# A change to a kernel

A Trainium2 kernel in raw Bass. Each change is traced through the code before it is run; then its result is given, and at the end why.

## The inputs

From the reference program:

~~~python
D_MODEL = 1024
BATCH = 1
SEQ = 1024
DEPTH = 2
GRID_W = 64
CTX_LEN = 256
ROPE_THETA = 10000.0
Q_BLOCK = 128
EPS = 1e-6
HALF_WIDTH = D_MODEL // 2
A_HEAD_DIM = 64
A_HEADS = HALF_WIDTH // A_HEAD_DIM
A_KV_HEADS = 2
A_WIDTH = A_HEADS * A_HEAD_DIM
A_KV_WIDTH = A_KV_HEADS * A_HEAD_DIM
B_HEAD_DIM = 128
B_HEADS = HALF_WIDTH // B_HEAD_DIM
B_WIDTH = B_HEADS * B_HEAD_DIM
B_CONV = 3
B_CHUNK = 128
IN_EVEN = A_WIDTH + 2 * A_KV_WIDTH + 4 * B_WIDTH + 4 * B_HEADS
MIX_EVEN = A_WIDTH + B_WIDTH
C_HEAD_DIM = 64
C_V_DIM = 2 * C_HEAD_DIM
C_HEADS = HALF_WIDTH // C_V_DIM
C_WIDTH = C_HEADS * C_V_DIM
D_HEADS = 4
D_Q_LORA = 256
D_KV_LORA = 128
D_NOPE = 64
D_ROPE = 32
D_V_DIM = HALF_WIDTH // D_HEADS
D_WIDTH = D_HEADS * D_V_DIM
IN_ODD = 3 * C_WIDTH + D_Q_LORA + D_KV_LORA + D_ROPE
MIX_ODD = C_WIDTH + D_WIDTH
N_EXPERTS = 32
N_GROUPS = 4
TOP_K = 2
D_EXPERT = 512
MOE_BLOCK = 128
kernel_name = "hybrid_gqa_mlstm_diffattn_mla_moe_prefix_dit"
~~~

The reference program's inputs, by name, type and shape:

~~~text
x: float32 [1, 1024, 1024]
c: float32 [1, 1024]
ctx: float32 [1, 256, 1024]
c_ctx: float32 [1024]
w_ada: float32 [2, 1024, 6144]
b_ada: float32 [2, 6144]
g_mix: float32 [2, 1024]
g_ffn: float32 [2, 1024]
e_w_in: float32 [1, 1024, 2832]
e_w_out: float32 [1, 1024, 1024]
e_g_q: float32 [1, 64]
e_g_k: float32 [1, 64]
e_conv_w: float32 [1, 3, 1024]
e_conv_b: float32 [1, 1024]
e_b_gates: float32 [1, 16]
e_g_h: float32 [1, 512]
o_w_in: float32 [1, 1024, 1952]
o_w_out: float32 [1, 1024, 1024]
o_g_qc: float32 [1, 64]
o_g_kc: float32 [1, 64]
o_lam: float32 [1, 4, 64]
o_g_sub: float32 [1, 128]
o_g_cq: float32 [1, 256]
o_w_uq: float32 [1, 256, 384]
o_g_ckv: float32 [1, 128]
o_w_ukv: float32 [1, 128, 768]
o_g_qd: float32 [1, 96]
o_g_kd: float32 [1, 96]
w_router: float32 [1024, 32]
b_router: float32 [32]
w1: float32 [2, 32, 1024, 512]
w3: float32 [2, 32, 1024, 512]
w2: float32 [2, 32, 512, 1024]
~~~

## The kernel

This version passes the check below. Parts that the changes do not touch are left out, as marked.

~~~python
import math
from contextlib import ExitStack
import numpy as np
import concourse.bass as bass
from concourse import mybir
F32 = mybir.dt.float32
I32 = mybir.dt.int32
U32 = mybir.dt.uint32
F32R = mybir.dt.float32r
ALU = mybir.AluOpType
ACT = mybir.ActivationFunctionType
AX = mybir.AxisListType
P = 128
D = 1024
KD = D // P
SEQ, CTX = 1024, 256
T = SEQ + CTX
NT, NTC = T // P, CTX // P
NTL = NT - NTC
# ... lines 20 to 22 left out
AH, AD, AKV = 8, 64, 2
BH, BD = 4, 128
AW, AKW, BW = AH * AD, AKV * AD, BH * BD
IN_EVEN = AW + 2 * AKW + 4 * BW + 4 * BH
# ... lines 27 to 32 left out
NE, NG, DE = 32, 4, 512
# ... lines 34 to 42 left out
FIXED = 2
# ... lines 44 to 49 left out
class Count:
# ... lines 51 to 59 left out
    def turn(self, i, per):
        if i is None:
            return
        self.start = self.base + self.k if not hasattr(self, "start") or self.start is None else self.start
        self.base, self.k, self.per = self.start + i * per, 0, per
    def turned(self, turns):
        assert self.k == self.per, (self.k, self.per)
        self.base, self.k, self.start = self.start + turns * self.per, 0, None
# ... lines 68 to 71 left out
def rstd(dve, c, out, v, s1, s2):
    def own():
        dve.wait_ge(*c.now())
    def weighed(to, y):
        if v.shape[1] == 1:
            dve.tensor_scalar(to, y, y, v, ALU.mult, ALU.mult).then_inc(*c.up())
        else:
            dve.tensor_tensor(to, y, y, ALU.mult).then_inc(*c.up())
            own()
            dve.tensor_tensor(to, to, v, ALU.mult).then_inc(*c.up())
# ... lines 82 to 99 left out
EARLY = 2 * D // 512
# ... lines 101 to 114 left out
def ada_load(eng, A, q, dst, done):
    layer, col = q // (NCHUNK // 2), q % (NCHUNK // 2) * 512
    eng.dma_start(dst, A["w_ada"][layer, :, col:col + 512].rearrange("(k p) n -> p k n", p=P)).then_inc(done, 16)
# ... lines 118 to 123 left out
W_QKV, W_GATES, W_Z, W_V = 0, AW + 2 * AKW, AW + 2 * AKW + 4 * BH, AW + 2 * AKW + 4 * BH + 2 * BW
W_COLUMNS = ((W_QKV, (0, AW + 2 * AKW), 0), (W_GATES, (IN_EVEN - 4 * BH, IN_EVEN), 0),
             (W_V, (AW + 2 * AKW + 2 * BW, IN_EVEN - 4 * BH), 1), (W_Z, (AW + 2 * AKW, AW + 2 * AKW + 2 * BW), 2))
def modulation(nc, g, A, L):
    with nc.cleanup_on_exit():
        last = nc.alloc_sbuf_tensor("wa_last", [P, KD * 512], F32)
# ... lines 130 to 141 left out
        turned, tanh_done, silu_done, picked = (nc.alloc_semaphore(n) for n in ("turned", "tanh_done", "silu_done", "picked"))
        x_sq = nc.alloc_semaphore("mod_x_sq")
        mod_mm, row_out, mod_turned = (nc.alloc_semaphore("mod_" + n) for n in ("mm", "row_out", "turned"))
        c = Count(nc, "dve_step")
        with nc.Block() as block:
# ... lines 147 to 160 left out
            def _(pe):
# ... lines 162 to 164 left out
                pe.transpose(ps_cols[:, 128:128 + COLS_B], rows_b[:, :], g.ident[0:COLS_B, 0:COLS_B]).then_inc(turned, 1)
                pe.wait_ge(silu_done, 1)
                pe.wait_ge(picked, 1)
                def turn(q):
                    pe.wait_ge(row_out, q + 1)
                    ada_turn(pe, L, ps_mt, 4 * q, mrow[:, q % 2, :], mod_turned)
                for q in range(EARLY):
# ... lines 172 to 175 left out
                    if q:
                        turn(q - 1)
                turn(EARLY - 1)
# ... lines 179 to 199 left out
            def _(dve):
                dve.memset(L.cs[:, :, :], 0.0).then_inc(*c.up())
                dve.wait_ge(turned, 1)
# ... lines 203 to 243 left out
def rope_pairs(dve, c, S, x3, out3, cos, sin):
    a, b = S.ra[:, 0:x3.shape[1], 0:cos.shape[2]], S.rb[:, 0:x3.shape[1], 0:cos.shape[2]]
    for first, second, op, at in ((cos, sin, ALU.subtract, 0), (sin, cos, ALU.add, 1)):
        dve.wait_ge(*c.now())
        dve.tensor_tensor(a, x3[:, :, 0::2], first, ALU.mult).then_inc(*c.up())
# ... lines 249 to 252 left out
def walk_tiles(eng, tile, c=None, per=0):
    tile(0, 0)
    tile(0, 1)
    with eng.Fori(0, PAIRS - 2) as j:
        if c:
            c.turn(j, per)
        tile(j + 1, 0)
        tile(j + 1, 1)
    if c:
        c.turned(PAIRS - 2)
    tile(PAIRS - 1, 0)
    tile(PAIRS - 1, 1)
def place_of(i, h):
    final = isinstance(i, int) and i == PAIRS - 1
    first = isinstance(i, int) and i == 0 and h == 0
    return first, final, final and h == 1, (i, 0) if h else (i - 1, 1), (i + 1, 0) if h else (i, 1)
def is_tile(i, h, n):
    return isinstance(i, int) and i * 2 + h == n
def modulation_of(g, layer, i, h, k):
    kind = 1 if isinstance(i, int) and i == 0 else 0
    return g.gain[:, layer, 0, k:k + 1, kind], g.mod[:, layer * 48 + V_SH1 * KD + k:layer * 48 + V_SH1 * KD + k + 1, kind]
def even_project(nc, g, A, L):
    QK = AW + AKW
    Z0, V0 = W_Z, W_V
    with nc.cleanup_on_exit():
# ... lines 278 to 296 left out
        def s(name):
            return nc.alloc_semaphore("ep_" + name)
# ... lines 299 to 314 left out
        with nc.Block() as block:
            @block.sync
            def _(sp):
# ... lines 318 to 342 left out
                assert (2 * SUMMED - 1) // 3 + 1 == NTL - 1
# ... lines 344 to 357 left out
            def _(pe):
                pe.sem_inc(qt_done, 1)
                def transposes(i, h):
                    pe.wait_ge(xh_ready, i * 2 + h + 1)
                    if not isinstance(i, int) or i > 0:
# ... lines 363 to 391 left out
                def turn_qk(i, h):
# ... lines 393 to 395 left out
                    to = h
                    if place_of(i, h)[2]:
                        to = 0
# ... lines 399 to 403 left out
                    for j in range(4):
                        pe.transpose(ps_ab[:, to, 0, j * P:(j + 1) * P], qkr[:, j * P:(j + 1) * P], g.ident)
                    pe.transpose(ps_ab[:, to, 1, 0:P], qkr[:, AW:AW + P], g.ident).then_inc(qt_done, 1)
                def tile(i, h):
                    first, final, last, before, after = place_of(i, h)
                    rows(i, h, (0, 1))
                    if not first:
# ... lines 411 to 424 left out
            def _(act):
                act.sem_inc(r_act, 3)
                def squares(i, h):
                    act.wait_ge(x_in[h], i * 16 + 16)
                    if not isinstance(i, int) or i > 0:
# ... lines 430 to 433 left out
                def modulate(i, h):
                    act.wait_ge(t_done, i * 4 + 2 * h + 2)
                    for k in range(8):
                        gain, shift = modulation_of(g, 0, i, h, k)
                        m = act.activation(hT[:, h, k, :], ps_ab[:, h, k // 4, (k % 4) * P:(k % 4 + 1) * P], ACT.Identity, scale=gain, bias=shift)
# ... lines 439 to 453 left out
                def channels_out(i, h, halves=(0, 1)):
# ... lines 455 to 457 left out
                    for half in halves:
                        act.wait_ge(z_done, i * 4 + 2 * h + half + 1)
                        for cc in range(4 * half, 4 * half + 4):
                            m = act.activation(L.zT[:, cc, bass.ds(i * 256 + h * P, P)], ps_ab[:, h, half, (cc % 4) * P:(cc % 4) * P + P], ACT.Identity,
                                               scale=L.halfw[:, cc + 8:cc + 9], bias=L.halfw[:, cc + 24:cc + 25])
# ... lines 463 to 478 left out
                act.sem_inc(vo_out, 16)
                act.sem_inc(qk_ready, 1)
                def tile(i, h):
                    first, final, last, before, after = place_of(i, h)
                    rows_out(i, h)
                    if not first:
# ... lines 485 to 499 left out
                act.sem_inc(x_sq, 2)
# ... lines 501 to 506 left out
            def _(dve):
                dve.sem_inc(r_dve, 1)
# ... lines 509 to 514 left out
                def rows_out(i, h):
# ... lines 516 to 518 left out
                    dve.tensor_tensor(L.gates[:, bass.ds(i * 2 + h, 1), :], ps_r[:, 1, 2 * AKW:2 * AKW + 4 * BH].unsqueeze(1),
                                      g.bc["e_b_gates"].unsqueeze(1), ALU.add).then_inc(r_dve, 1)
                def norm_rope(i, h):
# ... lines 522 to 532 left out
                    dve.sem_inc(qk_ready, 1)
# ... lines 534 to 562 left out
                def summed(u):
# ... lines 564 to 567 left out
                    for k in range(4 * half, 4 * half + 4):
                        for kind in range(2):
                            by, to = L.cs[:, k, kind:kind + 1], acc[n % 2][kind]
                            if k == 0:
                                m = dve.tensor_scalar(to, slabs[:, k, :], by, None, ALU.mult)
                            else:
                                dve.wait_ge(*c.but(1))
                                m = dve.scalar_tensor_tensor(out=to, in0=slabs[:, k, :], scalar=by, in1=to, op0=ALU.mult, op1=ALU.add)
                            m.then_inc(*c.up())
                    dve.wait_ge(*c.now())
                    dve.sem_inc(slab_used[half], 1)
# ... lines 579 to 581 left out
                def tile(i, h):
                    first, final, last, before, after = place_of(i, h)
# ... lines 584 to 587 left out
                    if not first:
# ... lines 589 to 607 left out
                dve.sem_inc(xh_ready, 2)
# ... lines 609 to 614 left out
def even_mlstm(nc, g, A, L):
    NC = 64
    def s(name):
        return nc.alloc_semaphore("ml_" + name)
    with nc.cleanup_on_exit():
# ... lines 620 to 622 left out
        cur = nc.alloc_sbuf_tensor("ml_cur", [P, 4, 4, BH], F32)
# ... lines 624 to 627 left out
        arena = nc.alloc_sbuf_tensor("ml_arena", [P, 4 * T], F32)
        spare = nc.alloc_sbuf_tensor("ml_spare", [P, 4 * 2 * BH * P], F32)
        bc = [room[:, 2 * n * BH * P:2 * (n + 1) * BH * P].rearrange("p (n f) -> p n f", n=2) for room in (spare, arena) for n in range(2)]
        row_dram = nc.dram_tensor("ml_rows", (2, 2, NC, P), F32, kind="Internal").ap()
        staging = nc.alloc_sbuf_tensor("ml_staging", [P, 4, 4, BH, P], F32)
        qs, ks, qa, tm = (staging[:, :, n, :, :] for n in range(4))
        RAW = (EARLY + SUMMED, LAST[0])
        units = [("whole", q) for q in range(*RAW)] + [("sums", 0, 4), ("sums", 4, 8), ("sums", 8, SUMMED)]
        LATE = len(units)
        VV, HW = 4 * BH * (P + 4), 2 * BH * P
        third = nc.alloc_sbuf_tensor("ml_third", [P, VV + 2 * HW], F32)
        tb = [L.hb[:, 2 * n:2 * n + 2, :].rearrange("p t n -> p (t n)").rearrange("p (a n) -> p a n", n=2 * P) for n in range(2)]
        vv = third[:, 0:VV].rearrange("p (b h e) -> p b h e", b=4, h=BH)
        sw, kg = (third[:, VV + n * HW:VV + (n + 1) * HW].rearrange("p (d h t) -> p d h t", d=2, h=BH) for n in range(2))
        wa = [staging[:, 2 * n:2 * n + 2, :, :, :].rearrange("p a b h t -> p (a b h t)").rearrange("p (k n) -> p k n", n=512) for n in (0, 1)]
        wa.append(arena[:, 0:KD * 512].rearrange("p (k n) -> p k n", n=512))
        wa.append(third[:, 0:KD * 512].rearrange("p (k n) -> p k n", n=512))
        wa.append(spare[:, 2 * 2 * BH * P:2 * 2 * BH * P + KD // 2 * 512].rearrange("p (k n) -> p k n", n=512))
        ARENA, THIRD = 3, 4
        assert LATE == 5
        wt = nc.alloc_sbuf_tensor("ml_wt", [P, 2, BH, P], F32)
        mrow = wt[:, :, :, :].rearrange("p d h t -> p d (h t)")
        C = nc.alloc_sbuf_tensor("ml_C", [P, 2, BH, P + 4], F32)
        dn = nc.alloc_sbuf_tensor("ml_dn", [P, 3, BH], F32)
        ps_s = nc.alloc_psum_tensor("ml_ps_s", [P, 2, 512], F32)
# ... lines 653 to 664 left out
        staged, s_done, k_done, n_done, c_done = s("staged"), s("s_done"), s("k_done"), s("n_done"), s("c_done")
        w_ready, sw_ready, kg_ready, h_out, c_out = (s("w_ready"), s("sw_ready"), s("kg_ready"), s("h_out"),
                                                              s("c_out"))
        def place(ps, h):
            return ps[:, 0, h * 129:(h + 1) * 129] if h < 3 else ps[:, 1, 0:129]
        def sums(d, h):
# ... lines 671 to 685 stand in the diff
                def load(n):
                    unit = units[n]
                    if unit[0] == "sums":
                        _, a, b = unit
# ... lines 690 to 694 left out
                def rows_in(b, step):
                    d, row = b % 2, step * 4 + 4 * (b // 2)
                    for n in range(2):
                        src = row_dram[n, d:d + 1, bass.ds(row, BH), :].rearrange("d r t -> d (r t)")
                        sp.dma_start(bc[b][:, n, :], src.to_broadcast([P, BH * P])).then_inc(loaded[b], 16)
                def values_in(b, tiles):
# ... lines 701 to 707 stand in the diff
                        sp.wait_ge(ada_mm, THIRD)
                        values_in(0, tiles)
                        values_in(1, tiles)
                        sp.wait_ge(ada_mm, ARENA)
                        rows_in(2, step)
                        rows_in(3, step)
                        values_in(2, tiles)
                        values_in(3, tiles)
# ... lines 716 to 725 stand in the diff
                pool.memset(m_row[:, :, :], 0.0).then_inc(blank, 1)
                pool.memset(sel[:, :, :], 0.0).then_inc(blank, 1)
                pool.wait_ge(blank, 3)
                for kind in range(2):
# ... lines 730 to 733 left out
                pool.sem_inc(staged, 20)
                pool.wait_ge(z_out, 2)
                pool.memset(L.hb[:, 0:4, :], 0.0).then_inc(cleared, 1)
                pool.wait_ge(tabs_ready, 1)
                def body(it, step, tiles):
# ... lines 739 to 758 stand in the diff
                def product(n):
                    pe.wait_ge(ada_in[n], 16)
                    if n >= 2:
                        pe.wait_ge(ada_row, n - 1)
# ... lines 763 to 769 left out
                def turn(n):
                    pe.wait_ge(ada_row, n + 1)
                    if units[n][0] == "sums":
                        _, a, b = units[n]
                        each = g.ident[0:32 * (b - a), 0:32 * (b - a)].rearrange("p (j w) -> p j w", w=32)[:, :, 0:2]
                        for m in range(4):
                            at = 8 * a + m * 2 * (b - a)
                            mm = pe.matmul(ps_n[:, 0, at:at + 2 * (b - a)], mrow[0:32 * (b - a), n % 2, m * P:(m + 1) * P], each, start=True, stop=True)
                        mm.then_inc(ada_turned, 1)
                    else:
                        ada_turn(pe, L, ps_n[:, 0, :], 4 * (units[n][1] - EARLY), mrow[:, n % 2, :], ada_turned)
                pe.wait_ge(lf_ready, 1)
                pe.matmul(ps_s[:, 0, 0:NC], g.consts[:, 2 * P:3 * P], lf[:, 0:NC], start=True, stop=True)
                pe.matmul(ps_s[:, 1, 0:NC], g.consts[:, 3 * P:4 * P], lf[:, NC:2 * NC], start=True, stop=True)
# ... lines 784 to 799 left out
                pe.matmul(ps_s[:, 0, 0:P], g.ident[:, P - 1:P].to_broadcast([P, P]), ai_col, start=True, stop=True)
                pe.matmul(ps_s[:, 1, 0:P], g.ident[:, 0:1].to_broadcast([P, P]), ai_col, start=True, stop=True).then_inc(gp, 1)
                for n in range(2, LATE):
                    turn(n - 2)
                    product(n)
# ... lines 805 to 812 stand in the diff
                def keys(u, b):
                    pe.wait_ge(kg_ready, u + 2)
                    for h in range(BH):
                        mm = pe.transpose(ps_k[:, 0, h * P:(h + 1) * P], ks[:, b, h, :], g.ident)
                    mm.then_inc(k_done, 1)
# ... lines 818 to 824 stand in the diff
                        pe.wait_ge(vv_in[b], it * 16 + 16)
                        pe.wait_ge(h_out, u + 1)
                        pe.wait_ge(c_out, u + 3)
                        for h in range(BH):
                            pe.matmul(sums(d, h), sw[:, d, h, :], vv[:, b, h, 0:129], start=True, stop=False)
                            mm = pe.matmul(sums(d, h), qa[:, b, h, :], C[:, d, h, 0:129], start=False, stop=True)
                        mm.then_inc(n_done, 1)
                        if more:
                            keys(u + 1, (b + 1) % 4)
                        pe.wait_ge(kg_ready, u + 3)
                        pe.wait_ge(c_out, u + 4)
                        for h in range(BH):
                            mm = pe.matmul(place(ps_c, h), kg[:, d, h, :], vv[:, b, h, 0:129], start=True, stop=True)
                        mm.then_inc(c_done, 1)
# ... lines 839 to 845 stand in the diff
                act.sem_inc(kg_ready, 2)
                def ada_out(n):
                    act.wait_ge(ada_mm, n + 1)
                    if n >= 2:
                        act.wait_ge(ada_turned, n - 1)
# ... lines 851 to 854 left out
                act.activation(a_col, bcum, ACT.Exp, scale=-1.0).then_inc(gate_exp, 1)
                act.wait_ge(gate_exp, 1)
                act.activation(g_col, a_col, ACT.Ln, bias=g.ones[:, 0:1]).then_inc(gate_ln, 1)
# ... lines 858 to 862 left out
                act.activation(ai_row, mx_row, ACT.Exp, scale=-1.0, bias=m_col[:, 1:2]).then_inc(ga, 1)
                act.activation(g_row, a_row, ACT.Exp, bias=m_col[:, 2:3]).then_inc(ga, 1)
# ... lines 865 to 869 left out
                act.activation(em_col, em_col, ACT.Exp, scale=-1.0).then_inc(ga, 1)
                for n in range(2, LATE):
                    ada_out(n)
                act.wait_ge(tabs_ready, 1)
                act.wait_ge(ada_turned, LATE)
# ... lines 875 to 891 stand in the diff
                    dve.wait_ge(*c.now())
                def gated(cc):
                    dve.wait_ge(t_out, cc + 1)
                    z = L.zT[:, 4 * cc:4 * cc + 4, T - 2 * P:T]
                    dve.scalar_tensor_tensor(out=z, in0=tb[cc], scalar=1.0, in1=z, op0=ALU.add, op1=ALU.mult).then_inc(z_out, 1)
# ... lines 897 to 899 left out
                for dst, at in ((ig, 0), (dec, 4)):
                    v = [dst[:, d * NC:d * NC + 40].rearrange("p (s h) -> p s h", h=BH) for d in range(2)]
# ... lines 902 to 915 left out
                dve.sem_inc(joined, 1)
# ... lines 917 to 919 left out
                dve.tensor_copy(bcum[:, 0:NC], ps_s[:, 0, 0:NC]).then_inc(*c.up())
                dve.tensor_copy(bcum[:, NC:2 * NC], ps_s[:, 1, 0:NC]).then_inc(*c.up())
# ... lines 922 to 937 left out
                dve.sem_inc(gd, 1)
# ... lines 939 to 947 left out
                dve.sem_inc(gd, 1)
# ... lines 949 to 956 left out
                dve.tensor_copy(dec[:, 0:NC], ps_s[:, 0, 0:NC]).then_inc(*c.up())
                dve.tensor_copy(dec[:, NC:P], ps_s[:, 1, NC:P]).then_inc(*c.up())
                own()
                dve.wait_ge(ga, 3)
                dve.sem_inc(tabs_ready, 1)
                dve.sem_inc(sw_ready, 2)
                dve.sem_inc(n_done, 2)
                dve.sem_inc(h_out, 2)
                dve.sem_inc(c_out, 4)
                dve.wait_ge(ada_turned, LATE)
                for _, a, b in units[2:]:
                    to = slice(4 * (EARLY + a), 4 * (EARLY + b))
                    dve.tensor_tensor(g.mod[:, to, :].rearrange("p (j m) w -> p j m w", m=4), ps_n[:, 0, 8 * a:8 * b].rearrange("p (m j w) -> p j m w", m=4, w=2),
                                      L.ba[:, to].rearrange("p (j m) -> p j m", m=4).unsqueeze(3).to_broadcast([P, b - a, 4, 2]), ALU.add).then_inc(ada_done, 1)
                to = slice(4 * RAW[0], 4 * RAW[1])
                dve.tensor_tensor(g.mod[:, to, :], ps_n[:, 0, 8 * SUMMED:8 * (RAW[1] - EARLY)].rearrange("p (a w) -> p a w", w=2),
                                  L.ba[:, to].unsqueeze(2).to_broadcast([P, to.stop - to.start, 2]), ALU.add).then_inc(ada_done, 1)
                own()
                dve.wait_ge(ada_done, 4)
                for layer, n in ((0, 1), (1, 0)):
                    ada_gain(dve, g, layer, n).then_inc(*c.up())
                dve.memset(vv[:, :, :, P:P + 4], 1.0).then_inc(*c.up())
# ... lines 979 to 995 stand in the diff
                        three = three.rearrange("p (h e) -> p h e", e=129)[:, :, 128]
                        for to, of in ((slice(0, 3), three), (slice(3, 4), fourth)):
                            dve.scalar_tensor_tensor(out=dn[:, 0, to], in0=of, scalar=-1.0, in1=cur[:, b, 2, to], op0=ALU.mult, op1=ALU.max).then_inc(*c.up())
                        own()
                        for to, of in ((slice(0, 3), three), (slice(3, 4), fourth)):
                            dve.scalar_tensor_tensor(out=dn[:, 2, to], in0=of, scalar=1.0, in1=dn[:, 0, to], op0=ALU.mult, op1=ALU.max).then_inc(*c.up())
                        own()
                        dve.reciprocal(dn[:, 1, :], dn[:, 2, :]).then_inc(*c.up())
                        own()
                        for h in range(BH):
                            o = L.hb[:, bass.ds(tile, 1), h * P:(h + 1) * P]
                            w = dve.scalar_tensor_tensor(out=o, in0=sums(d, h)[:, 0:P].unsqueeze(1), scalar=dn[:, 1, h:h + 1], in1=o, op0=ALU.mult, op1=ALU.add)
                        w.then_inc(h_out, 1)
                        dve.wait_ge(c_done, u + 5)
                        for h in range(BH):
# ... lines 1011 to 1020 stand in the diff
    pairs = [(t, j) for t in tiles for j in range(NJ)]
    ntiles = lambda t: NTC if t < NTC else NT
    SCALE = AD ** -0.5
    def chunks_of(t):
        keys = ntiles(t) * P
# ... lines 1026 to 1052 left out
    def s(name):
        return nc.alloc_semaphore("ea_" + name)
    with nc.cleanup_on_exit():
# ... lines 1056 to 1058 left out
        mins = nc.alloc_sbuf_tensor("ea_mins", [P, 3, AKV, 4], F32)
        sums = nc.alloc_sbuf_tensor("ea_sums", [P, 2, AH], F32)
# ... lines 1061 to 1064 left out
        ps_s = nc.alloc_psum_tensor("ea_ps_s", [P, 2, AKV, 512], F32)
# ... lines 1066 to 1068 left out
        s_done, s_out, m_ready, e_done = s("s_done"), s("s_out"), s("m_ready"), s("e_done")
# ... lines 1070 to 1072 left out
        def turned(eng, group):
            who, value = turn_of[group]
            eng.wait_ge(t_act if who == "act" else t_dve, value)
# ... lines 1076 to 1078 left out
        with nc.Block() as block:
# ... lines 1080 to 1095 left out
            def _(pool):
                for n, (j, k) in enumerate(slabs):
                    pool.wait_ge(slab_in[n % 4], 16 * (n // 4 + 1))
                    w = pool.tensor_scalar(slab[:, n % 4, :], slab[:, n % 4, :], g.cs[:, k, 0:1], None, ALU.mult)
                    if k == 0:
                        w.then_inc(slab_added, 1)
                        pool.sem_inc(slab_scaled, 1)
# ... lines 1103 to 1108 left out
            def _(pe):
                def scores(n, ci):
# ... lines 1111 to 1115 left out
                    for kv in range(AKV):
                        rows = slice(AD * kv, AD * kv + AD)
                        pe.matmul(ps_s[:, k % 2, kv, 0:b - a], L.qT[rows, j, t * P:(t + 1) * P], L.kT[rows, a:b],
                                  start=True, stop=True).then_inc(s_done, 1)
                def turn(n, i):
                    t, j = pairs[n]
                    group = group_of[n, i]
                    if i == 0:
                        pe.wait_ge(e_done, 2 * n + 2)
                    if group >= BANKS:
                        turned(pe, group - BANKS)
                    for m in range(4):
                        kt, kv = 2 * i + m // 2, m % 2
                        mm = pe.transpose(ps_t[:, group % BANKS, m * P:(m + 1) * P], sx[n % 3][:, kv, kt * P:(kt + 1) * P], g.ident)
                    mm.then_inc(t_done, 1)
                def spread(t):
                    group = r_group[t]
                    pe.wait_ge(inv_ready, t + 1)
                    turned(pe, group - BANKS)
# ... lines 1135 to 1154 left out
                for n, (t, j) in enumerate(pairs):
# ... lines 1156 to 1159 left out
                    for i in range(min(groups, FIRST)):
                        turn(n, i)
# ... lines 1162 to 1168 left out
                    for i in range(FIRST, groups):
                        turn(n, i)
# ... lines 1171 to 1174 left out
            def _(act):
                def exps(n):
# ... lines 1177 to 1180 left out
                    for kv in range(AKV):
                        act.wait_ge(m_ready, 2 * n + kv + 1)
                        act.activation(sx[n % 3][:, kv, 0:keys], sx[n % 3][:, kv, 0:keys], ACT.Exp, scale=-1.0,
                                       bias=mins[:, n % 3, kv, 3:4], accum_out=sums[:, t % 2, kv * NJ + j:kv * NJ + j + 1]).then_inc(e_done, 1)
# ... lines 1185 to 1212 left out
            def _(dve):
                def own():
                    dve.wait_ge(*c.now())
                def scores_out(n, ci):
# ... lines 1217 to 1221 left out
                    for kv in range(AKV):
                        dve.wait_ge(s_done, 2 * k + kv + 1)
                        dve.tensor_scalar(sx[n % 3][:, kv, a:b], ps_s[:, k % 2, kv, 0:b - a], -SCALE, BIG, ALU.mult, ALU.min,
# ... lines 1225 to 1269 left out
def mix_out(nc, g, A, layer, M, R):
    tag = f"mo{layer}_"
    HW = 512
    def s(name):
        return nc.alloc_semaphore(tag + name)
# ... lines 1275 to 1281 left out
    NH = 1 if M.turned else 2
    with nc.cleanup_on_exit():
# ... lines 1284 to 1296 left out
        sums = nc.alloc_sbuf_tensor(tag + "sums", [P, len(M.late), 512], F32) if M.late else None
# ... lines 1298 to 1319 left out
        with nc.Block() as block:
            @block.sync
            def _(sp):
                if M.gate is not None:
                    sp.dma_start(M.gate[:, 0:2, :], M.gate_rows[:, 0:2, :]).then_inc(gate_in[0], 16)
                for n in range(4):
                    if M.turned and n < 2:
# ... lines 1327 to 1354 left out
            def _(pool):
                def own():
                    pool.wait_ge(*pc.now())
                for n, (tile, kind) in enumerate(tiles):
                    pool.wait_ge(stats, 1 + sum(n >= a for a, _ in groups[1:]))
# ... lines 1360 to 1364 left out
                    last = pool.tensor_tensor(r3, r3, M.gain, ALU.mult)
                    if M.gate is not None:
# ... lines 1367 to 1370 left out
                        last = pool.tensor_tensor(r, r, M.gate[:, n, :], ALU.mult)
                    last.then_inc(normed, 1)
            @block.tensor
            def _(pe):
# ... lines 1375 to 1394 left out
                def out(n):
                    if n:
                        pe.wait_ge(o_free, n)
                    for half in range(2):
                        for k in range(KD):
                            if half == 0 and k % 4 == 0 and (k or not M.turned):
                                pe.wait_ge(c_act, NH * n + NH - 1 + k // 4)
                            if n == 0 and half == 0 and k % 2 == 0:
                                pe.wait_ge(w_in[k // 2], 32 if M.turned and k < 4 else 16)
                            row = M.turned(tiles[n][0], k) if M.turned and k < 4 else cT[:, n % 2, k, :]
# ... lines 1405 to 1514 left out
            def _(dve):
# ... lines 1516 to 1518 left out
                for a, b in groups:
# ... lines 1520 to 1529 left out
                    dve.sem_inc(stats, 1)
# ... lines 1531 to 1568 left out
def even_mix(g, A, L):
    M = Shared()
    M.sections = [(1, 0, 1), (NTL // 2, NTC, 0)]
    M.w_out = A["e_w_out"][0]
    M.x_rows = lambda t: g.x_dram[t * P:(t + 1) * P, :]
    M.x_from = lambda t: A["ctx"][0, t * P:(t + 1) * P, :] if t < NTC else A["x"][0, (t - NTC) * P:(t - NTC + 1) * P, :]
    M.heads, M.rows = BH, L.hb[:, :, :]
# ... lines 1576 to 1579 left out
    M.turned = lambda t, k: L.catT[:, k, t * P:(t + 1) * P]
# ... lines 1581 to 1594 left out
def odd_front(nc, g, A, L, R):
# ... lines 1596 to 1599 left out
    lat = lambda n: n >= NTC
    lats = lambda n: max(0, n - NTC)
    def s(name):
        return nc.alloc_semaphore("of_" + name)
    with nc.cleanup_on_exit():
# ... lines 1605 to 1616 left out
        qk2 = nc.alloc_sbuf_tensor("of_qk2", [P, 2 * DH, DK], F32)
        qkr2 = nc.alloc_sbuf_tensor("of_qkr2", [P, 2 * DH, P], F32)
# ... lines 1619 to 1637 left out
        with nc.Block() as block:
            @block.sync
            def _(sp):
# ... lines 1641 to 1654 left out
                for n in range(NT + 1):
# ... lines 1656 to 1660 left out
                    if n == 1:
                        sp.wait_ge(x_new, NTC)
# ... lines 1663 to 1667 left out
                sp.wait_ge(x_st, 16 * NTL)
# ... lines 1669 to 1767 left out
            def _(act):
# ... lines 1769 to 1776 left out
                def modulate(n):
# ... lines 1778 to 1781 left out
                    for k in range(KD if n else KD // 2):
                        m = act.activation(hT[:, n % 2, k, :], ps_a[:, k // 4, (k % 4) * P:(k % 4 + 1) * P], ACT.Identity,
                                           scale=g.gain[:, 1, 0, k:k + 1, kind], bias=g.mod[:, 48 + V_SH1 * KD + k:48 + V_SH1 * KD + k + 1, kind])
# ... lines 1785 to 1814 left out
                def turned_qk(n):
                    act.wait_ge(qt_done, n + 1)
                    if lat(n):
                        act.copy(L.qcT[:, :, (n - NTC) * P:(n - NTC + 1) * P], ps_a[:, 0, :].rearrange("p (a n) -> p a n", n=P))
                    act.copy(L.kcT[:, :, n * P:(n + 1) * P], ps_a[:, 1, :].rearrange("p (a n) -> p a n", n=P)).then_inc(qt_out, 1)
                def turned_lat(n):
                    act.wait_ge(lt_done, n + 1)
                    if lat(n):
                        act.copy(L.qdT[:, :, (n - NTC) * P:(n - NTC + 1) * P], ps_x[:, 0, :].rearrange("p (a n) -> p a n", n=P))
# ... lines 1824 to 1856 left out
                act.activation(e12[:, :], e12[:, :], ACT.Exp).then_inc(lam_exp, 1)
# ... lines 1858 to 1880 left out
            def _(dve):
# ... lines 1882 to 1884 left out
                def combine_tile(n):
                    dve.wait_ge(y_scaled, n + 1)
                    if n in (0, NTC):
# ... lines 1888 to 1927 left out
                def rope(n, src, dst, width, at):
# ... lines 1929 to 1932 left out
                    for first, second, op, to in ((cos, sin, ALU.subtract, 0), (sin, cos, ALU.add, 1)):
                        own()
                        dve.tensor_tensor(a, src[:, :, 0::2], first, ALU.mult).then_inc(*c.up())
                        dve.tensor_tensor(b, src[:, :, 1::2], second, ALU.mult).then_inc(*c.up())
                        own()
                        dve.tensor_tensor(dst[:, :, to::2], a, b, op).then_inc(*c.up())
                def heads_out(n):
# ... lines 1940 to 1946 left out
                    to = x3 if lat(n) else r3
                    for gain, at in (("o_g_qc", 0), ("o_g_kc", NHQ)):
                        if at >= part.start:
                            dve.tensor_tensor(to[:, at:at + NHQ, :], x3[:, at:at + NHQ, :], L.gain[gain].unsqueeze(1).to_broadcast([P, NHQ, CD]), ALU.mult).then_inc(*c.up())
# ... lines 1951 to 1953 left out
                    dve.sem_inc(qkr_ready, 1)
                def latent_heads_out(n):
# ... lines 1956 to 1960 left out
                    for gain, at in (("o_g_qd", 0), ("o_g_kd", DH)):
                        if at >= part.start:
                            gn = L.gain[gain].unsqueeze(1).to_broadcast([P, DH, DK])
                            dve.tensor_tensor(qkr2[:, at:at + DH, 0:DN], qk2[:, at:at + DH, 0:DN], gn[:, :, 0:DN], ALU.mult).then_inc(*c.up())
                            to = qk2 if lat(n) else qkr2
                            dve.tensor_tensor(to[:, at:at + DH, DN:DK], qk2[:, at:at + DH, DN:DK], gn[:, :, DN:DK], ALU.mult).then_inc(*c.up())
# ... lines 1967 to 1969 left out
                    dve.sem_inc(lr_ready, 1)
# ... lines 1971 to 1998 left out
def odd_attend(nc, g, A, L):
    units = [(t, kind, i) for t in range(NTL) for kind, i in
# ... lines 2001 to 2004 left out
    NC, NG_ = len(CHUNKS), len(GROUPS)
# ... lines 2006 to 2013 left out
    def s(name):
        return nc.alloc_semaphore("oa_" + name)
    with nc.cleanup_on_exit():
        sx, pT = L.sx, L.pT
        mins = nc.alloc_sbuf_tensor("oa_mins", [P, 3, 2, 4], F32)
        sums = nc.alloc_sbuf_tensor("oa_sums", [P, 3, 2], F32)
        inv = nc.alloc_sbuf_tensor("oa_inv", [P, 3, 4], F32)
        ps_s = nc.alloc_psum_tensor("oa_ps_s", [P, 2, 2, 512], F32)
# ... lines 2022 to 2024 left out
        s_done, s_out, m_ready, e_done, mixed = s("s_done"), s("s_out"), s("m_ready"), s("e_done"), s("mixed")
        t_done, t_out, o_done, o_out = s("t_done"), s("t_out"), s("o_done"), s("o_out")
        vc_in, vd_in = s("vc_in"), s("vd_in")
        with nc.Block() as block:
# ... lines 2029 to 2035 left out
            def _(pe):
                def scores(n, ci):
# ... lines 2038 to 2041 left out
                    for part in range(2):
# ... lines 2043 to 2047 left out
                        pe.matmul(ps_s[:, k % 2, part, 0:b - a], q, keys, start=True, stop=True).then_inc(s_done, 1)
                def turn(J, gi):
                    n, m = jobs[J]
                    group = NG_ * J + gi
                    if gi == 0:
                        if units[n][1] == "diff":
                            pe.wait_ge(mixed, mixes[n])
                        else:
                            pe.wait_ge(e_done, 2 * n + m + 1)
                    if group > 1:
                        pe.wait_ge(t_out, group - 1)
                    for at, kt in enumerate(GROUPS[gi]):
                        mm = pe.transpose(ps_t[:, group % 2, at * P:(at + 1) * P], sx[:, n % 3, m, kt * P:(kt + 1) * P], g.ident)
                    mm.then_inc(t_done, 1)
# ... lines 2062 to 2079 left out
                for n in range(N):
                    turns = [(J, gi) for J in jobs_in(n) for gi in range(NG_)]
                    late = [(J, gi) for J in jobs_in(n - 1) for gi in range(NG_)] if n else []
                    for at in range(max(len(turns), len(late))):
# ... lines 2084 to 2086 left out
                        if at < len(turns):
                            turn(*turns[at])
# ... lines 2089 to 2094 left out
            def _(act):
                def exp(n, part):
                    act.wait_ge(m_ready, 2 * n + part + 1)
                    act.activation(sx[:, n % 3, part, :], sx[:, n % 3, part, :], ACT.Exp, scale=-1.0,
                                   bias=mins[:, n % 3, part, 3:4], accum_out=sums[:, n % 3, part:part + 1]).then_inc(e_done, 1)
# ... lines 2100 to 2107 left out
                for n in range(N):
                    turns = [(J, gi) for J in jobs_in(n) for gi in range(NG_)]
                    for at, (J, gi) in enumerate(turns):
# ... lines 2111 to 2114 left out
            def _(dve):
                def own():
                    dve.wait_ge(*c.now())
                def scores_out(n, ci):
# ... lines 2119 to 2121 left out
                    for part in range(2):
                        dve.wait_ge(s_done, 2 * k + part + 1)
                        dve.tensor_scalar(sx[:, n % 3, part, a:b], ps_s[:, k % 2, part, 0:b - a], -SCALE[units[n][1]], BIG, ALU.mult, ALU.min,
# ... lines 2125 to 2167 left out
def odd_mix(g, A, L):
    M = Shared()
    M.sections = [(NTL // 2, 0, 0)]
# ... lines 2171 to 2177 left out
    M.turned = None
# ... lines 2179 to 2181 left out
def route(nc, g, A, layer, R, nt, early, block):
# ... lines 2183 to 2186 left out
    def s(name):
        return nc.alloc_semaphore(tag + name)
# ... lines 2189 to 2199 left out
    rounds, first = sb("rounds", NE), sb("first", NE)
# ... lines 2201 to 2251 left out
    def _(dve):
# ... lines 2253 to 2304 left out
        dve.sem_inc(ranked, 1)
# ... lines 2306 to 2318 left out
        dve.tensor_tensor(first[:, :], ends[:, :], rounds[:, :], ALU.subtract).then_inc(*c.up())
        own()
        dve.scalar_tensor_tensor(out=diag[0:NE, :], in0=first[0:NE, :], scalar=float(UNIT), in1=choose[0:NE, :], op0=ALU.mult, op1=ALU.mult).then_inc(*c.up())
# ... lines 2322 to 2325 left out
        dve.scalar_tensor_tensor(out=first[:, :], in0=number[:, :], scalar=-2.0, in1=first[:, :], op0=ALU.mult, op1=ALU.add).then_inc(*c.up())
        own()
        dve.scalar_tensor_tensor(out=first[:, :], in0=first[:, :], scalar=64.0, in1=rounds[:, :], op0=ALU.mult, op1=ALU.add).then_inc(*c.up())
        own()
        dve.tensor_scalar(R.table[:, 0:NE], first[:, :], -1.0, None, ALU.add).then_inc(*c.up())
        dve.tensor_copy(R.table[:, NE:NE + 1], ends[:, NE - 1:NE]).then_inc(*c.up())
        own()
        dve.sem_inc(R.tabled, 1)
# ... lines 2334 to 2375 left out
def experts(nc, g, A, layer, M, R, block):
    tag = f"ex{layer}_"
    def s(name):
        return nc.alloc_semaphore(tag + name)
# ... lines 2380 to 2393 left out
    def total_rounds(eng):
        return eng.value_load(R.table[0:1, NE:NE + 1], min_val=2 * NE, max_val=MAXB)
    def inside(v, low, high):
        return nc.s_assert_within(v, low, high, skip_runtime_bounds_check_because="MAXB rounds at most, two at least for an expert")
    def span_of(eng, u):
        entry = eng.value_load(R.table[0:1, u:u + 1], min_val=1, max_val=64 * 256 - 1)
        return inside(entry // 64, 0, MAXB - 2 * NE) + 2 * u, inside(entry % 64, 1, T // UNIT)
    @block.sync
    def _(sp):
        for u in range(3, NE):
            e = expert_of(sp, R, u)
            for c in range(CHUNKS):
# ... lines 2406 to 2410 left out
                if chunk == 0 or (of, chunk) == (0, 0):
                    start, more = span_of(sp, of)
                    last = start + more
                sp.wait_ge(w_used, last * CHUNKS + (3, 3, 5, 5, 12, 13)[chunk])
                load_chunk(sp, A, layer, R, e, u, c)
        if layer:
            start, more = span_of(sp, NE - 3)
            sp.wait_ge(w_used, (start + more) * CHUNKS + 3)
            for n in range(NTL):
                sp.dma_start(R.x_left(n), M.x_rows(n)).then_inc(R.x_in, 16)
        else:
            start, more = span_of(sp, NE - 3)
            sp.wait_ge(w_used, (start + more) * CHUNKS + 13)
# ... lines 2424 to 2426 left out
    def _(pool):
        def gather(gb, at):
            pool.tensor_copy(idx[:, at:at + 1], R.list[:, bass.ds(gb, 1)]).then_inc(idx_done, 1)
            pool.wait_ge(idx_done, gb + 1)
            pool.sem_inc(idx_seen, 1)
# ... lines 2432 to 2434 left out
        def take_rows(i, at):
            pool.wait_ge(gathered[at], i * 16 + 16)
            pool.wait_ge(x_turned, i * AHEAD + (at + 1))
            pool.sem_inc(xs_free, 1)
            pool.tensor_copy(xs, xg[:, at * 256:(at + 1) * 256]).then_inc(x_ready, 1)
            pool.wait_ge(x_ready, i * AHEAD + (at + 1))
        pool.sem_inc(x_turned, 1)
# ... lines 2442 to 2453 left out
        with pool.Fori(1, fours) as i:
            for at in range(AHEAD):
                take_rows(i, at)
                gather(nc.s_assert_within(i * AHEAD + (AHEAD + at), 2 * AHEAD, LISTW - 1, skip_runtime_bounds_check_because="rounds more than there are, which nothing reads"), at)
        for at in range(AHEAD):
            pool.wait_ge(gathered[at], fours * 16 + 16)
        pool.sem_inc(idx_seen, 1)
    @block.tensor
    def _(pe):
        pe.sem_inc(y_out, 1)
# ... lines 2464 to 2496 left out
        pe.sem_inc(w_used, 2)
        for u in range(NE):
            start, more = span_of(pe, u)
# ... lines 2500 to 2509 left out
        for reached in (x_turned, up_done, y_done):
            pe.sem_inc(reached, AHEAD)
    @block.scalar
    def _(act):
        act.sem_inc(th_used, 1)
        for b in range(AHEAD):
            act.sem_inc(y_st[b], 16)
# ... lines 2517 to 2541 left out
        act.sem_inc(written, 1)
    @block.vector
    def _(dve):
        dve.sem_inc(h_ready, 1)
# ... lines 2546 to 2569 left out
        dve.sem_inc(th_used, AHEAD)
def combine(nc, g, A, M, R, block):
    def s(name):
        return nc.alloc_semaphore("cb_" + name)
# ... lines 2574 to 2583 left out
    def _(sp):
# ... lines 2585 to 2587 left out
        sp.wait_ge(x_st, 16 * NTL)
    @block.gpsimd
    def _(pool):
# ... lines 2591 to 2594 left out
        pool.sem_inc(R.stored, 1)
# ... lines 2596 to 2627 left out
    def _(dve):
        dve.wait_ge(row_out, 1)
        dve.wait_ge(R.x_in, 16 * NTL)
# ... lines 2631 to 2641 left out
def ffn(nc, g, A, layer, M, R, nt, upto):
    with nc.cleanup_on_exit():
        with nc.cleanup_on_exit():
            R.list = nc.alloc_sbuf_tensor(f"list{layer}", [P, LISTW], I32)
# ... lines 2646 to 2665 left out
def build(nc, A, out, upto=99, only=None):
# ... lines 2667 to 2674 left out
    g.cs = nc.alloc_sbuf_tensor("cs", [P, KD, 32], F32)
# ... lines 2676 to 2780 left out
def constants():
# ... lines 2782 to 2785 left out
    turned = list(range(FIXED)) + [r for r in spread if r >= FIXED]
# ... lines 2787 to 2817 left out
~~~

## The check

Each version is built for the chip and then run in the instruction-level simulator with its race detector on. The run must end, and the outputs must be finite and agree with the reference within bounds. A version can fail by a data race, a semaphore race, a deadlock, NaN or inf, wrong values, a read of memory that it has not written, or a refusal by the build. The simulator fills memory that was never written with NaN and refuses most reads of bytes that still belong to an earlier tile. The race detector takes semaphore waits and drains, with what follows from them, as order. Queue order serves between TensorE's matmuls and transposes, except in the row-tile case below; on another engine it does not order a compute instruction's write after an earlier compute instruction's read, whatever the distance. It also counts as data races, when nothing orders them, two engines on one PSUM bank and 32-partition quadrant, reads included; two matmuls from different row tiles of one tiling mode into one bank and quadrant; and two Pool instructions in which different Q7 cores both read or both write the same 16 partitions, the cores being counted from each operand's start partition. A wait on an engine's compute instruction covers its earlier compute instructions. Most reads of SBUF or PSUM bytes last written under another tensor's name are refused, padding included.

## Change 1, to the kernel above

~~~diff
--- before.py
+++ after.py
@@ -671,15 +671,22 @@
             if d == 0:
                 return place(ps_n, h)
             return ps_s[:, 1, h * 129:(h + 1) * 129] if h < 3 else ps_k[:, 1, 0:129]
-        def turns(eng, body):
-            body(0, 0, lambda par: (par, 1 - par))
-            with eng.Fori(0, NTL // 2) as i:
-                body(i + 1, i * 2 + 2, lambda par: (i * 2 + 2 + par, i * (-2) + 9 - par))
-        def turns_to_last(eng, body):
-            body(0, 0, lambda par: (par, 1 - par))
-            with eng.Fori(0, NTL // 2 - 1) as i:
-                body(i + 1, i * 2 + 2, lambda par: (i * 2 + 2 + par, i * (-2) + 9 - par))
-            body(NTL // 2, NTL, lambda par: (NTL + par, NTC + 1 - par))
+        def tiles_of(it):
+            return lambda par: (it * 2 + par, (NTC - 1 if it == 0 else NT + 1 - 2 * it) - par)
+        def turns(body):
+            for it in range(NTL // 2 + 1):
+                body(it, it * 2, tiles_of(it))
+        first, slot_of = {}, {}
+        for u in range(2 * NT):
+            tile = tiles_of(u // 4)(u % 4 // 2)[u % 2]
+            if tile not in slot_of:
+                first[u] = len(slot_of)
+                slot_of[tile] = len(slot_of)
+        seen = lambda u: sum(n < u for n in first)
+        rooms = [(arena, 2 * 2 * BH * P + n * BH * P) for n in range(6)] + [(spare, 2 * 2 * BH * P + n * BH * P) for n in range(4)]
+        kept_at = lambda tile: rooms[slot_of[tile]][0][:, rooms[slot_of[tile]][1]:rooms[slot_of[tile]][1] + BH * P]
+        kept = s("kept")
+        steps_to = lambda u: 20 + 4 * (u + 1) + seen(u + 1)
         with nc.Block() as block:
             @block.sync
             def _(sp):
@@ -701,7 +708,7 @@
                     tok = tiles(b // 2)[b % 2] * P
                     sp.dma_start(vv[:, b, :, 0:P], g.vo_dram[bass.ds(tok, P), 0:BW].rearrange("p (h e) -> p h e", e=P)).then_inc(vv_in[b], 16)
                 def body(it, step, tiles):
-                    if isinstance(it, int):
+                    if it == 0:
                         sp.wait_ge(rows_out, 32)
                         rows_in(0, step)
                         rows_in(1, step)
@@ -716,10 +723,10 @@
                     else:
                         for b in range(4):
                             sp.wait_ge(c_done, it * 4 + b + 1)
-                            sp.wait_ge(staged, (it * 4 + b) * 5 + 5)
+                            sp.wait_ge(staged, steps_to(it * 4 + b - 4))
                             rows_in(b, step)
                             values_in(b, tiles)
-                turns(sp, body)
+                turns(body)
             @block.gpsimd
             def _(pool):
                 pool.memset(tab[:, 2:11, :], 0.0).then_inc(blank, 1)
@@ -739,20 +746,21 @@
                     for par in range(2):
                         for d in range(2):
                             b, tile = 2 * par + d, tiles(par)[d]
-                            if isinstance(it, int) and it == 0 and b in (0, 2):
+                            if it == 0 and b in (0, 2):
                                 pool.wait_ge(ada_mm, (1, 2)[b // 2])
                             pool.wait_ge(c_done, it * 4 + b + 1)
                             pool.wait_ge(w_ready, it * 4 + b + 1)
                             pool.wait_ge(c_out, it * 4 + b + 1)
                             pool.tensor_copy(cur[:, b, :, :], cols4[:, :, bass.ds(step * 4 + 4 * par + d * NC, BH)]).then_inc(staged, 1)
                             q = L.zT[:, 0:4, bass.ds(tile * P, P)]
-                            pool.tensor_copy(qs[:, b, :, :], q).then_inc(staged, 1)
+                            if it * 4 + b in first:
+                                pool.tensor_copy(qs[:, b, :, :], q).then_inc(staged, 1)
                             pool.tensor_copy(ks[:, b, :, :], L.zT[:, 4:8, bass.ds(tile * P, P)]).then_inc(staged, 1)
                             pool.wait_ge(loaded[b], it * 32 + 32)
                             pool.tensor_tensor(tm[:, b, :, :], g.consts[:, (4 + d) * P:(5 + d) * P].unsqueeze(1).to_broadcast([P, BH, P]),
                                                bc[b][:, 0, :].rearrange("p (h t) -> p h t", t=P), ALU.subtract).then_inc(staged, 1)
                             pool.tensor_tensor(qa[:, b, :, :], q, bc[b][:, 1, :].rearrange("p (h t) -> p h t", t=P), ALU.mult).then_inc(staged, 1)
-                turns(pool, body)
+                turns(body)
             @block.tensor
             def _(pe):
                 pe.sem_inc(c_done, 4)
@@ -805,8 +813,12 @@
                 turn(LATE - 2)
                 turn(LATE - 1)
                 def scores(u, b):
-                    pe.wait_ge(staged, u * 5 + 25)
+                    pe.wait_ge(staged, steps_to(u))
+                    if u not in first:
+                        return
                     pe.wait_ge(sw_ready, u + 2)
+                    if first[u]:
+                        pe.wait_ge(kept, first[u])
                     for h in range(BH):
                         mm = pe.matmul(ps_s[:, 0, h * P:(h + 1) * P], ks[:, b, h, :], qs[:, b, h, :], start=True, stop=True)
                     mm.then_inc(s_done, 1)
@@ -818,7 +830,7 @@
                 def body(it, step, tiles):
                     for b in range(4):
                         d, u = b % 2, it * 4 + b
-                        more = b < 3 or not isinstance(it, int) or it < NTL // 2
+                        more = u + 1 < 2 * NT
                         if more:
                             scores(u + 1, (b + 1) % 4)
                         pe.wait_ge(sw_ready, u + 3)
@@ -839,7 +851,7 @@
                 scores(0, 0)
                 keys(0, 0)
                 pe.wait_ge(ada_done, 4)
-                turns_to_last(pe, body)
+                turns(body)
             @block.scalar
             def _(act):
                 act.sem_inc(w_ready, 4)
@@ -875,17 +887,20 @@
                 def body(it, step, tiles):
                     for b in range(4):
                         d, u = b % 2, it * 4 + b
-                        act.wait_ge(staged, u * 5 + 25)
-                        act.wait_ge(sw_ready, u + 1)
+                        act.wait_ge(staged, steps_to(u))
+                        act.wait_ge(sw_ready, u + (1 if u in first else 2))
+                        if u not in first:
+                            act.wait_ge(kept, seen(u))
+                        to = wt[:, d, :, :] if u in first else ps_s[:, 0, :].rearrange("p (h t) -> p h t", t=P)
                         for h in range(BH):
-                            w = act.activation(wt[:, d, h, :], tm[:, b, h, :], ACT.Exp, bias=cur[:, b, 0, h:h + 1])
+                            w = act.activation(to[:, h, :], tm[:, b, h, :], ACT.Exp, bias=cur[:, b, 0, h:h + 1])
                         w.then_inc(w_ready, 1)
                         act.wait_ge(k_done, u + 1)
                         act.wait_ge(c_done, u + 3)
                         for h in range(BH):
                             w = act.activation(kg[:, d, h, :], ps_k[:, 0, h * P:(h + 1) * P], ACT.Copy, scale=cur[:, b, 1, h:h + 1])
                         w.then_inc(kg_ready, 1)
-                turns(act, body)
+                turns(body)
             @block.vector
             def _(dve):
                 def own():
@@ -979,17 +994,23 @@
                 own()
                 dve.wait_ge(cleared, 3)
                 def weigh(u, d):
-                    dve.wait_ge(s_done, u + 1)
-                    dve.wait_ge(w_ready, u + 5)
-                    dve.wait_ge(n_done, u + 1)
-                    dve.tensor_tensor(sw[:, d, :, :], ps_s[:, 0, :].rearrange("p (h t) -> p h t", t=P), wt[:, d, :, :], ALU.mult).then_inc(sw_ready, 1)
+                    place_kept = kept_at(tiles_of(u // 4)(u % 4 // 2)[d])
+                    if u in first:
+                        dve.wait_ge(s_done, first[u] + 1)
+                        dve.wait_ge(w_ready, u + 5)
+                        dve.wait_ge(n_done, u + 1)
+                        dve.tensor_tensor(sw[:, d, :, :], ps_s[:, 0, :].rearrange("p (h t) -> p h t", t=P), wt[:, d, :, :], ALU.mult).then_inc(sw_ready, 1)
+                        dve.tensor_copy(place_kept, ps_s[:, 0, :]).then_inc(kept, 1)
+                    else:
+                        dve.wait_ge(w_ready, u + 5)
+                        dve.wait_ge(n_done, u + 1)
+                        dve.wait_ge(kept, seen(u))
+                        dve.tensor_tensor(sw[:, d, :, :], ps_s[:, 0, :].rearrange("p (h t) -> p h t", t=P), place_kept.rearrange("p (h t) -> p h t", t=P), ALU.mult).then_inc(sw_ready, 1)
                 def body(it, step, tiles):
-                    if not isinstance(it, int):
-                        c.turn(it - 1, 4 * 5)
                     for b in range(4):
                         d, u = b % 2, it * 4 + b
                         tile = tiles(b // 2)[d]
-                        if b < 3 or not isinstance(it, int) or it < NTL // 2:
+                        if u + 1 < 2 * NT:
                             weigh(u + 1, 1 - d)
                         dve.wait_ge(n_done, u + 3)
                         three, fourth = (ps_n[:, 0, 0:387], ps_n[:, 1, 128:129]) if d == 0 else (ps_s[:, 1, 0:387], ps_k[:, 1, 128:129])
@@ -1011,10 +1032,8 @@
                             w = dve.scalar_tensor_tensor(out=C[:, d, h, 0:129], in0=C[:, d, h, 0:129], scalar=cur[:, b, 3, h:h + 1],
                                                          in1=place(ps_c, h), op0=ALU.mult, op1=ALU.add)
                         w.then_inc(c_out, 1)
-                    if not isinstance(it, int):
-                        c.turned(NTL // 2 - 1)
                 weigh(0, 0)
-                turns_to_last(dve, body)
+                turns(body)
 def even_attend(nc, g, A, L):
     NJ = AH // AKV
     tiles = list(range(NT))
~~~

### Trace

1. Hunks in order.
 - `turns`/`turns_to_last` become one Python loop over `it`. New tables appear (`first`, `slot_of`, `seen`, `rooms`, `kept_at`, `steps_to`), plus semaphore `kept`.
 - sync: the first-trip test becomes `it == 0`, and the `staged` wait uses `steps_to`.
 - gpsimd: the `qs` copy runs only for units in `first`, so `staged` rises by 4 or 5 per unit.
 - tensor: `scores` returns early for repeat units and otherwise also waits on `kept`; `more` is rewritten.
 - scalar: on repeat units the exponentials go to PSUM `ps_s[:, 0, :]` instead of `wt`.
 - vector: `weigh` saves scores into parts of `arena` and `spare`, or reads them back. `c.turn`/`c.turned` go.

2. Tiles, by hand (NT=10, NTC=2, NTL=8). `range(NTL // 2 + 1)` gives it 0..4, so 20 units = `2 * NT`.
 - it=0 gives (par, 1-par). it=1 gives (2+par, 9-par), as the old loop did at i=0. it=4 gives (8+par, 3-par), which equals the old last call `(NTL + par, NTC + 1 - par)`.
 - Units 0..3 visit tiles 0, 1, 1, 0. Units 4..11 visit 2, 9, 3, 8, 4, 7, 5, 6. Units 12..19 visit 6, 5, 7, 4, 8, 3, 9, 2.
 - So `first` = {0:0, 1:1, 4:2, 5:3, 6:4, 7:5, 8:6, 9:7, 10:8, 11:9}, ten slots, and every tile returns exactly once.

3. Do the rooms fit and stay clear of `bc`? BH*P = 512.
 - `arena` is 4*1280 = 5120 wide, and its rooms run from 2048 to 2048+6*512 = 5120. `spare` is 4*2*512 = 4096 wide, and its rooms run 2048..4096.
 - `bc` takes columns 0..2048 of each. The bounds are exact, with no overlap.

4. The rooms also hold weight slabs: `wa[2]` is arena 0..4096 and `wa[4]` is spare 2048..4096. Could a kept copy land while PE reads a slab?
 - The vector engine executes `dve.wait_ge(ada_turned, LATE)` before `weigh(0, 0)`. PE issues `turn(LATE - 1)` after every `product`, and each product waits for its DMA on `ada_in`. A wait on that PE instruction covers the earlier products, so slab loads and reads are over.
 - Whether arena 4096..5120 had an earlier user lies in left-out lines; no printed line gives it one.
 - Kept bytes are written and read under the same tensor names.

5. `staged` arithmetic. It starts at 20. Pool adds cur, ks, tm, qa, plus qs for a first unit.
 - After unit 0 it is 25, and `steps_to(0)` = 20+4+1 = 25. After unit 2 it is 34, and `steps_to(2)` = 20+12+2 = 34. After unit 19 it is 20+80+10 = 110 = `steps_to(19)`.
 - sync at it=1, b=0 waits for `steps_to(0)` = 25, matching the old 4*5+5 = 25. It still means that unit u-4 has finished reading `bc[b]`.

6. `s_done` now rises once per first unit. `weigh` waits for `first[u] + 1`: unit 4 needs 3, and units 0, 1, 4 supply exactly three. Repeat units do not wait for it. `k_done` still rises each unit, because `keys` is called outside the early return.

7. Is staging lost to PE on a repeat unit? `scores` executes `pe.wait_ge(staged, steps_to(u))` before `return`, so `keys(u, b)` and the later `qa` matmul read finished bytes. The skipped `sw_ready` wait of u+2 comes next anyway: body u-1 waits for `sw_ready` (u-1)+3.

8. PSUM bank 0 of `ps_s` now has PE, ScalarE and VectorE users. The Trainium skill says any two engines on one bank and quadrant collide, reads included, so each handover matters.
 - Repeat unit 2: ScalarE waits for `sw_ready` 4 (initial 2 plus weighs 0 and 1) and `kept` 2. `sw_ready` alone would leave the copy of unit 1 still reading the bank; `act.wait_ge(kept, seen(u))` with seen(2) = 2 covers it.
 - Repeat unit 3: `sw_ready` 5 means weigh 2 has read the bank.
 - First unit 4: PE waits for `sw_ready` 6 (weigh 3 done, itself after `w_ready` of unit 3) and `kept` 2.
 - First unit 5: `sw_ready` 7 and `kept` 3, so weigh 4's product and copy are done.
 - Repeat unit 12: `sw_ready` 14 and `kept` 10. From there PE never writes bank 0 again, and each ScalarE write waits for the previous weigh.
 - The other users, `sums` for d=1, sit in bank 1.

9. Could ScalarE's stricter wait close a cycle? w(u) needs weigh(u-1), which needs w(u-1), already earlier on ScalarE, and `n_done` u, i.e. unit u-3.
 - Before w(u), kg(u-1) needs keys(u-1), which PE issues in body u-2 after the sums of u-2. Those need weigh(u-2) and older `h_out` and `c_out` values.
 - VectorE issues weigh(u-1) at the head of body u-2, before waiting for `n_done` of u-2. Every edge goes to earlier work, and Pool runs four units ahead. No cycle.

10. Buffer reuse.
 - `wt[d]`: a first unit waits for `sw_ready` u+1, so weigh u-2 has read it.
 - `sw[d]`: both branches keep the `n_done` u+1 wait, so PE finished u-2.
 - `qs[b]`, `tm[b]`, `cur`: Pool's `c_done`, `w_ready` and `c_out` waits are unchanged and count one per unit.
 - VectorE's read of a kept slot after its own write: the Trainium skill warns that the engine's pipeline drain does not protect this. `dve.wait_ge(kept, seen(u))` closes it; unit 2 reads slot 1 with `kept` 2.

11. Values. The saved product is `ks` transposed times `qs`, both raw copies of `L.zT`, so it does not depend on direction. The decay factor stays per unit through `tm` and `cur`. Saved scores are fp32, multiplied by the same exponentials.

12. Legality. The repeat `tensor_tensor` has one PSUM input and one SBUF input. The ScalarE write to PSUM is fp32. Pool touches only SBUF. Views of 512 columns split as 4 x 128 match.

13. Counter `c`: without `turn`, an unrolled body simply raises `k`, and `now` follows; the old integer trip worked this way. Nothing printed uses `c` after the loop. New outer names such as `first` and `seen` could be shadowed only in left-out lines.

14. No fault found. The riskiest new access is ScalarE writing scores bank 0 just after VectorE's kept copy reads it. The `kept` wait in ScalarE and the matching one in `scores` close it. The forecast is that the version should pass, with remaining doubt on unseen users of `arena` and on semaphore count.

Verdict before the run: it passes the check (chance of passing: 83 in 100).

### Result

The version passed the check.

## Why change 1 passed

A near version failed with a semaphore race:

~~~text
SemaphoreRace: Activation (I-3777) waits for semaphore $134 ml_staged >= 25, which can be met by Pool (I-2925) (incremented it to 20), Pool (I-2933) (incremented it to 21), Pool (I-2934) (incremented it to 22), Pool (I-2935) (incremented it to 23), Pool (I-2937) (incremented it to 24), Pool (I-2938) (incremented it to 25) and also by Pool (I-2925) (incremented it to 20), Pool (I-2933) (incremented it to 21), Pool (I-2934) (incremented it to 22), Pool (I-2935) (incremented it to 23), Pool (I-2937) (incremented it to 24), Pool (I-2953) (incremented it to 32): on hardware the wait may pass after either.
~~~

From that version to this one:

~~~diff
--- before.py
+++ after.py
@@ -687,4 +687,5 @@
         kept_at = lambda tile: rooms[slot_of[tile]][0][:, rooms[slot_of[tile]][1]:rooms[slot_of[tile]][1] + BH * P]
         kept = s("kept")
+        steps_to = lambda u: 20 + 4 * (u + 1) + seen(u + 1)
         with nc.Block() as block:
             @block.sync
@@ -723,5 +724,5 @@
                         for b in range(4):
                             sp.wait_ge(c_done, it * 4 + b + 1)
-                            sp.wait_ge(staged, (it * 4 + b) * 5 + 5)
+                            sp.wait_ge(staged, steps_to(it * 4 + b - 4))
                             rows_in(b, step)
                             values_in(b, tiles)
@@ -755,6 +756,4 @@
                             if it * 4 + b in first:
                                 pool.tensor_copy(qs[:, b, :, :], q).then_inc(staged, 1)
-                            else:
-                                pool.sem_inc(staged, 1)
                             pool.tensor_copy(ks[:, b, :, :], L.zT[:, 4:8, bass.ds(tile * P, P)]).then_inc(staged, 1)
                             pool.wait_ge(loaded[b], it * 32 + 32)
@@ -815,5 +814,5 @@
                 turn(LATE - 1)
                 def scores(u, b):
-                    pe.wait_ge(staged, u * 5 + 25)
+                    pe.wait_ge(staged, steps_to(u))
                     if u not in first:
                         return
@@ -889,5 +888,5 @@
                     for b in range(4):
                         d, u = b % 2, it * 4 + b
-                        act.wait_ge(staged, u * 5 + 25)
+                        act.wait_ge(staged, steps_to(u))
                         act.wait_ge(sw_ready, u + (1 if u in first else 2))
                         if u not in first:
~~~

The easiest break is `staged`, since a repeat unit no longer copies `qs` while its waiters still count steps. The near version kept five counts per unit with `pool.sem_inc(staged, 1)` where the copy was skipped.

Its message says that Activation's wait for 25, unit 0's five steps after the initial 20, can be met by I-2938 or by I-2953, which reaches 32. Counted from the code, 32 is 20 + 5 + 5, then unit 2's `cur` copy (31) and its `sem_inc` (32). So I-2953 is that bare increment. The Trainium skill states the rule: a sequencer-only instruction waits only for earlier engine instructions to be dispatched, so its increment, with no wait or drain before it that covers them, does not signal their completion. The increment could therefore land ahead of Pool work still in flight and stand in for the fifth step. Pool's `c_done`, `w_ready` and `c_out` waits do not hold it back at unit 2: each asks for 3, and the printed `sem_inc` lines start each at 4.

The passing version deletes the `else` branch, so after the initial 20 every `staged` step is attached to a Pool compute instruction. `steps_to` makes the thresholds fit: 25 after unit 0, 34 after unit 2, 110 after unit 19.

On a chip. No chip run of this version is shown, and a pass in the simulator leaves that open.

The trace in hindsight. The forecast was right. Step 5 decided it: its counts of 25, 34 and 110 agree with `20 + 4 * (u + 1) + seen(u + 1)`. It checked totals, and did not say that here each step comes from the instruction that does the work, which is what the near version broke. Step 8's bank handovers and step 10's `kept` wait recount correctly too. The pass settles in the simulator the doubts over earlier users of arena 4096..5120 (step 4), names shadowed in left-out lines (step 13) and the semaphore count (step 14).

To carry over. When a change makes a counted engine instruction conditional, check that no bare `sem_inc` fills its place in a count that other engines read as completion, unless it is ordered after the increments that a wait counts or after the wait itself, and that every threshold follows the new number of steps.
